# A change to a kernel

A Trainium2 kernel in Tile. Each change is traced through the code before it is run; then its result is given, and at the end why.

## The inputs

From the reference program:

~~~python
D_MODEL = 1024
BATCH = 1
SEQ = 256
DEPTH = 2
CHUNK = 64
Q_BLOCK = 128
EPS = 1e-6
NEG = -1e30
FOX_HEADS = 4
FOX_DIM = 64
DIFF_HEADS = 4
DIFF_QK = 64
DIFF_V = 2 * DIFF_QK
MLA_HEADS = 4
MLA_NOPE = 64
MLA_ROPE = 32
MLA_V = 64
MLA_Q_RANK = 256
MLA_KV_RANK = 128
ROPE_THETA = 10000.0
D_FF = 2816
CONV_W = 3
MIX_WIDTH = FOX_HEADS * FOX_DIM + DIFF_HEADS * DIFF_V + MLA_HEADS * MLA_V
IN_SIZES = (FOX_HEADS * FOX_DIM, FOX_HEADS * FOX_DIM, FOX_HEADS * FOX_DIM, FOX_HEADS,
            DIFF_HEADS * 2 * DIFF_QK, DIFF_HEADS * 2 * DIFF_QK, DIFF_HEADS * DIFF_V,
            MLA_Q_RANK, MLA_KV_RANK, MLA_ROPE)
IN_COLS = sum(IN_SIZES)
RET_HEAD_DIM = 128
RET_WIDTH = D_MODEL // 2
RET_HEADS = RET_WIDTH // RET_HEAD_DIM
HGRN_HEAD_DIM = 128
HGRN_WIDTH = D_MODEL - RET_WIDTH
HGRN_HEADS = HGRN_WIDTH // HGRN_HEAD_DIM
MIX_WIDTH_2 = RET_WIDTH + HGRN_WIDTH
IN_WIDTHS = [RET_WIDTH] * 4 + [HGRN_WIDTH] * 5
IN_COLS_2 = sum(IN_WIDTHS)
RET_CHUNK = 128
HGRN_CHUNK = 64
def setup_inputs(seed=0):
    out = dict(first_inputs(seed))
    for name, value in second_inputs(seed + 1).items():
        if name != "x":
            out[name + "_2"] = value
    return out
def setup_inputs(seed=0):
    import zlib
    import numpy as np
    out = dict(_drawn_inputs(seed))
    spreads = {}
    factors = {'q_norm_g': 8.0,
     'kv_norm_g': 6.026,
     'ret_norm_g_2': 3.542,
     'hgrn_norm_g_2': 3.692,
     'lower_bounds_2': 5.873,
     'norm2_g_2': 2.732,
     'final_norm_g_2': 2.824}
    for name, (base, spread) in spreads.items():
        noise = np.random.default_rng([zlib.crc32(name.encode()), seed]).standard_normal(out[name].shape)
        drawn = base * np.exp(spread * noise) if base else spread * noise
        out[name] = __import__('jax').numpy.asarray(drawn.astype(out[name].dtype))
    for name, factor in factors.items():
        out[name] = (out[name] * factor).astype(out[name].dtype)
    return out
~~~

## The kernel

This version passes the check below. Parts that the changes do not touch are left out, as marked.

~~~python
import math
from contextlib import ExitStack
import numpy as np
import concourse.bass as bass
import concourse.tile as tile
from concourse import mybir
from concourse._compat import with_exitstack
F32 = mybir.dt.float32
F32R = mybir.dt.float32r
U8 = mybir.dt.uint8
AF = mybir.ActivationFunctionType
OP = mybir.AluOpType
AX = mybir.AxisListType
PSUM = bass.MemoryType.PSUM
T = 256
D = 1024
KD = D // 128
DFF = 2816
NEG = -1e30
EPS = 1e-6
BIG = 3.0e38
R_LN1, R_LN2, R_DIFF, R_QN, R_KVN = 0, 16, 32, 34, 38
R_N1, R_N2, R_RET, R_HGRN, R_LB = 40, 56, 72, 80, 88
N_ROWS = 96
# ... lines 25 to 58 left out
def halves(n=2):
    return [(slice(i * 128, i * 128 + 128)) for i in range(n)]
def interleave(dense, chain):
    active, step, ready = [], 0, None
    chain = list(chain)
    if dense:
        ready = dense[0][0]()
    while step < len(dense) or active or chain:
        active = [g() for n, g in chain if n == step] + active
        chain = [(n, g) for n, g in chain if n > step]
        active = [g for g in active if next(g, StopIteration) is not StopIteration]
        if step < len(dense):
            now = ready
            if step + 1 < len(dense):
                ready = dense[step + 1][0]()
            dense[step][1](now)
        step += 1
class Net:
    def __init__(self, ctx, tc, a):
        self.ctx, self.tc, self.nc, self.a = ctx, tc, tc.nc, a
        self.C = self.pool(ctx, "consts")
        self.S = self.pool(ctx, "small", 8)
        self.pa = self.pool(ctx, "pacc", 4, space=PSUM)
        self.pm = self.pool(ctx, "pmm", 4, space=PSUM)
        self.n = 0
    def pool(self, ctx, name, bufs=1, **kw):
        return ctx.enter_context(self.tc.tile_pool(name=name, bufs=bufs, reuse_waits="tile", **kw))
    def nm(self, s):
        self.n += 1
        return f"{s}_{self.n}"
    def til(self, P, shape, tag, bufs=1, dt=F32):
        return P.tile(shape, dt, tag=tag, name=self.nm(tag), bufs=bufs)
    def acc(self):
        return self.pa.tile([128, 512], F32, tag="acc", name=self.nm("acc"))
    def mm(self):
        return self.pm.tile([128, 512], F32, tag="mm", name=self.nm("mm"))
    def small(self, n, tag="sm"):
        return self.S.tile([128, n], F32, tag=f"{tag}{n}", name=self.nm("sm"))
    def col(self, r):
        return self.pc[:, r:r + 1]
    def ring(self, ctx, name, size, **kw):
        self.RAW, self.ring_size, self.ring_next = self.pool(ctx, name, **kw), size, 0
    def raw(self, src, kc, n):
        t = self.RAW.tile([128, kc, n], F32, tag=f"raw{self.ring_next % self.ring_size}", name=self.nm("raw"))
        self.ring_next += 1
        self.nc.sync.dma_start(t, src)
        return t
    def split_w(self, src, kc, n):
        nc = self.nc
        raw = self.raw(src, kc, n)
        u = kc // 2
        parts = []
        for i in range(2):
            h = self.W.tile([128, u, n], F32R, tag="w", name=self.nm("wh"))
            l = self.W.tile([128, u, n], F32R, tag="w", name=self.nm("wl"))
            r = raw[:, i * u:i * u + u]
            nc.scalar.copy(h, r)
            nc.vector.tensor_sub(l, r, h.bitcast(F32))
            parts.append((h, l))
        return lambda k: (parts[k // u][0][:, k % u], parts[k // u][1][:, k % u])
    def split_x(self, h, l, src, scale=None):
        nc = self.nc
        if scale is None:
            nc.scalar.copy(h, src)
            nc.vector.tensor_sub(l, src, h.bitcast(F32))
        else:
            nc.scalar.activation(h, src, AF.Copy, scale=scale)
            nc.vector.scalar_tensor_tensor(l, src, scale, h.bitcast(F32), OP.mult, OP.subtract)
    def mm_T(self, out, w, ft, x, kc=8):
        nc = self.nc
        for k in range(kc):
            wh, wl = w(k)
            xh, xl = x(k)
            a, b = wh[:, ft * 128:ft * 128 + 128], wl[:, ft * 128:ft * 128 + 128]
            nc.tensor.matmul(out, lhsT=a, rhs=xh, start=k == 0, stop=False)
            nc.tensor.matmul(out, lhsT=a, rhs=xl, start=False, stop=False)
            nc.tensor.matmul(out, lhsT=b, rhs=xh, start=False, stop=k == kc - 1)
    def mm_tok(self, out, x, m, w, c0, n, start, stop):
        nc = self.nc
        (wh, wl), (xh, xl) = w, x
        a, b = xh[:, m * 128:m * 128 + 128], xl[:, m * 128:m * 128 + 128]
        nc.tensor.matmul(out, lhsT=a, rhs=wh[:, c0:c0 + n], start=start, stop=False)
        nc.tensor.matmul(out, lhsT=a, rhs=wl[:, c0:c0 + n], start=False, stop=False)
        nc.tensor.matmul(out, lhsT=b, rhs=wh[:, c0:c0 + n], start=False, stop=stop)
    def item_T(self, w_in, c0, X, done):
        def run(w):
            ps = self.acc()
            for ft in range(2):
                self.mm_T(ps[:, ft * T:ft * T + T], w, ft, X)
            done(ps)
        return [(lambda: self.split_w(w_in[:, c0:c0 + 256].rearrange("(k p) c -> p k c", p=128), 8, 256), run)]
    def items_tok(self, w_in, c0, n, X, done):
        acc = []
        def item(kk):
            def run(w):
                if kk == 0:
                    acc.extend(self.acc() for m in range(2))
                for k in range(4):
                    for m in range(2):
                        self.mm_tok(acc[m][:, :n], X(kk * 4 + k), m, w(k), 0, n, kk + k == 0, kk * 4 + k == 7)
                if kk == 1:
                    done(acc)
            return (lambda: self.split_w(w_in[kk * 512:kk * 512 + 512, c0:c0 + n]
                                         .rearrange("(k p) c -> p k c", p=128), 4, n), run)
        return [item(0), item(1)]
    def proj_T(self, w_in, c0, X):
        out = []
        interleave(self.item_T(w_in, c0, X, out.append), [])
        return out[0]
    def proj_tok(self, w_in, c0, n, X):
        out = []
        interleave(self.items_tok(w_in, c0, n, X, out.append), [])
        return out[0]
    def rpow(self, ms, k):
        r = self.small(k)
        self.nc.gpsimd.tensor_tensor(r, ms, self.mhalf[:, :k], OP.pow)
        return r
    def token_rstd(self, m, junk):
        nc = self.nc
        ss = self.small(2, "ss")
        for n in range(2):
            c = slice(n * 512, n * 512 + 512)
            nc.scalar.activation(junk[:, c], self.x[:, m, c], AF.Square, scale=D ** -0.5, accum_out=ss[:, n:n + 1])
        ms = self.small(1)
        nc.vector.scalar_tensor_tensor(ms, ss[:, 0:1], EPS, ss[:, 1:2], OP.add, OP.add)
        return self.rpow(ms, 1)
    def token_norm(self, P):
        nc = self.nc
        xs = self.til(P, [128, 2, D], "xs")
        for m in range(2):
            r = self.token_rstd(m, xs[:, m])
            for n in range(2):
                c = slice(n * 512, n * 512 + 512)
                nc.vector.tensor_scalar(xs[:, m, c], self.x[:, m, c], r, None, OP.mult)
        return xs
    def transposed(self, xs):
        for kk in range(KD // 2):
            ps = self.mm()
            for m in range(2):
                for j in range(2):
                    k = kk * 2 + j
                    self.nc.tensor.transpose(ps[:, j * T + m * 128:j * T + m * 128 + 128],
                                             xs[:, m, k * 128:k * 128 + 128], self.ident)
            for j in range(2):
                yield kk * 2 + j, ps[:, j * T:j * T + T]
    def norm_T(self, P, row):
        xs = self.token_norm(P)
        xh = self.til(P, [128, KD, T], "xh", dt=F32R)
        xl = self.til(P, [128, KD, T], "xl", dt=F32R)
        for k, ps in self.transposed(xs):
            self.split_x(xh[:, k], xl[:, k], ps, self.col(row + k))
        return lambda k: (xh[:, k], xl[:, k])
    def setup(self):
        nc, a, C = self.nc, self.a, self.C
        self.x = C.tile([128, 2, D], F32, name="x_res")
        for m in range(2):
            nc.sync.dma_start(self.x[:, m], a["x"][0, m * 128:m * 128 + 128, :])
        self.ident = C.tile([128, 128], F32, name="ident")
        nc.sync.dma_start(self.ident, a["ident"])
        self.mhalf = C.tile([128, 8], F32, name="mhalf")
        nc.vector.memset(self.mhalf, -0.5)
        self.pc = C.tile([128, N_ROWS], F32, name="pcols")
        with ExitStack() as st:
            R = self.pool(st, "rows")
            rows = R.tile([N_ROWS, 128], F32, name="rows")
            for j, (nme, r) in enumerate((("ln1_g", R_LN1), ("ln2_g", R_LN2), ("diff_norm_g", R_DIFF),
                                          ("q_norm_g", R_QN), ("kv_norm_g", R_KVN), ("norm1_g_2", R_N1),
                                          ("norm2_g_2", R_N2), ("ret_norm_g_2", R_RET), ("hgrn_norm_g_2", R_HGRN),
                                          ("lower_bounds_2", R_LB))):
                s = a[nme].rearrange("l (k p) -> (l k) p", p=128)
                (nc.scalar if j % 2 else nc.sync).dma_start(rows[r:r + s.shape[0]], s)
            ps = self.mm()
            nc.tensor.transpose(ps[:, :N_ROWS], rows, self.ident[:N_ROWS, :N_ROWS])
            nc.vector.tensor_copy(self.pc, ps[:, :N_ROWS])
    def const(self, P, name, shape, dt=F32):
        t = P.tile(shape, dt, name=f"c_{name}")
        self.nc.sync.dma_start(t, self.a[name])
        return t
    def setup_a(self, P):
# ... lines 238 to 244 left out
        lam = P.tile([128, 2, 4, 64], F32, name="lam_in")
        for j, nme in enumerate(("lam_q1", "lam_k1", "lam_q2", "lam_k2")):
            s = a[nme]
            q.dma_start(lam[:, :, j, :], bass.AP(tensor=s.tensor, offset=s.offset, ap=[[0, 128], [64, 2], [1, 64]]))
        fb = a["fgate_b"]
        self.fb = P.tile([128, 2, 4], F32, name="fgate_b")
        q.dma_start(self.fb, bass.AP(tensor=fb.tensor, offset=fb.offset, ap=[[0, 128], [4, 2], [1, 4]]))
        pr = P.tile([128, 2, 2, 64], F32, name="lam_pr")
        lv = lam.rearrange("p l (a b) d -> p l a b d", b=2)
        nc.vector.tensor_tensor(pr, lv[:, :, :, 0, :], lv[:, :, :, 1, :], OP.mult)
        sm = P.tile([128, 4], F32, name="lam_s")
        nc.vector.tensor_reduce(sm, pr.rearrange("p l a d -> p (l a) d"), AX.X, OP.add)
        ex = P.tile([128, 4], F32, name="lam_e")
        nc.scalar.activation(ex, sm, AF.Exp)
        exv = ex.rearrange("p (l a) -> p l a", a=2)
        self.lam = P.tile([128, 2], F32, name="lam")
        nc.vector.tensor_sub(self.lam, exv[:, :, 0], exv[:, :, 1])
        self.dg = P.tile([128, 2], F32, name="diff_g")
# ... lines 263 to 266 left out
    def setup_conv(self, P, A):
        nc, a = self.nc, self.a
        self.cv = P.tile([128, 2, 4, 44], F32, name="conv_cols")
        ps = self.mm()
        for l in range(2):
            crow = self.X.tile([44, 4, 128], F32, tag="xs", name=self.nm("crow"))
            nc.gpsimd.dma_start(crow[:, 0:3, :], a["conv_w"][l].rearrange("w (t p) -> t w p", p=128))
            nc.gpsimd.dma_start(crow[:, 3, :], a["conv_b"][l].rearrange("(t p) -> t p", p=128))
            for j in range(4):
                c = (l * 4 + j) * 44
                nc.tensor.transpose(ps[:, c:c + 44], crow[:, j, :], self.ident[:44, :44])
        nc.vector.tensor_copy(self.cv.rearrange("p a b c -> p (a b c)"), ps[:, :352])
    def softmax(self, A, ps, bias, tag):
        nc = self.nc
        ns = self.til(A, [128, 384], "ns", 3)
        mx = self.small(2, "mx")
        p = self.til(A, [128, 384], "p" + tag, 4 if tag == "0" else 3)
        rs = self.small(2, "rs")
        for m, (c, n) in enumerate(((0, 128), (128, 256))):
            nc.vector.tensor_tensor_reduce(ns[:, c:c + n], ps[:, c:c + n], bias[:, c:c + n], -1.0, BIG,
                                           OP.add, OP.min, accum_out=mx[:, m:m + 1])
            nc.scalar.activation(p[:, c:c + n], ns[:, c:c + n], AF.Exp, bias=mx[:, m:m + 1], scale=-1.0,
                                 accum_out=rs[:, m:m + 1])
        return p, rs
    def transpose_p(self, A, p):
        nc = self.nc
        ps = self.mm()
        for b in range(3):
            nc.tensor.transpose(ps[:, b * 128:b * 128 + 128], p[:, b * 128:b * 128 + 128], self.ident)
        pt = self.til(A, [128, 384], "pt", 3)
        nc.scalar.copy(pt, ps[:, :384])
        return pt
    def mixer_a(self, i, A, CA):
        nc, a = self.nc, self.a
        w_in = a["w_in"][i]
        X = self.norm_T(self.X, R_LN1 + i * 8)
        tile_ = lambda shape, tag, bufs=1, dt=F32: self.til(A, shape, tag, bufs, dt)
        QT = ((0, 128), (128, 256))
        o_pairs = {}
        def pair(k0):
            if k0 not in o_pairs:
                o_pairs[k0] = (self.til(self.X, [128, 2, T], "oh", 3, F32R), self.til(self.X, [128, 2, T], "ol", 3, F32R))
            return o_pairs[k0]
        wq = tile_([128, 2, 384], "wq")
        nc.sync.dma_start(wq, a["w_uq"][i].rearrange("(k p) c -> p k c", p=128))
# ... lines 312 to 316 left out
        kT = A.tile([96, 4, T], F32, tag="kT", name=self.nm("kT"))
        qT = A.tile([96, 4, T], F32, tag="qT", name=self.nm("qT"))
# ... lines 319 to 335 left out
        def latent():
# ... lines 337 to 349 left out
            for m in range(2):
# ... lines 351 to 356 left out
                self.rope_a_apply(A, qs[:, m, :, 64:96], pv[:, :, 64:96], 1, m, 4)
            for hh in range(2):
                ps = self.mm()
                for j in range(2):
                    nc.tensor.matmul(ps[0:64, j * T:j * T + T], lhsT=wkv[:, 2 * hh + j, 0, :], rhs=ckvT, start=True,
                                     stop=True)
                nc.scalar.copy(kT[0:64, 2 * hh:2 * hh + 2].rearrange("p a b -> p (a b)"), ps[0:64])
            yield
            for hh in range(2):
                ps = self.mm()
                for j in range(2):
                    for m in range(2):
                        c = (j * 2 + m) * 128
                        nc.tensor.transpose(ps[0:96, c:c + 128], qs[:, m, 2 * hh + j], self.ident)
                nc.vector.tensor_copy(qT[:, 2 * hh:2 * hh + 2].rearrange("p a b -> p (a b)"), ps[0:96])
            ps = self.mm()
            for m in range(2):
                nc.tensor.matmul(ps[:, m * 256:m * 256 + 256], lhsT=ckvT[:, m * 128:m * 128 + 128],
                                 rhs=wkv[:, :, 1, :], start=True, stop=True)
            nc.vector.tensor_copy(vm.rearrange("p a b -> p (a b)"), ps)
        dq, dk = tile_([128, 4, T], "dq"), tile_([128, 4, T], "dk")
        dv = tile_([128, 2, 512], "dv")
        def to_sb(dst, scale):
            return lambda ps: nc.scalar.activation(dst.rearrange("p a b -> p (a b)"), ps, AF.Copy, scale=scale)
        def dv_in(acc):
            for m in range(2):
                nc.scalar.copy(dv[:, m], acc[m])
            if i == 0:
                self.setup_conv(CA, A)
# ... lines 386 to 388 left out
        def fv_in(acc):
            for m in range(2):
                nc.vector.tensor_copy(fv[:, m], acc[m][:, :260])
        def fqk_in(dst, scale):
            def done(ps):
                for ft in range(2):
                    for j in range(2):
                        b = slice(64 * j, 64 * j + 64)
                        nc.scalar.activation(dst[b, 2 * ft + j], ps[b, ft * T:ft * T + T], AF.Copy, scale=scale)
            return done
        def gates():
            z, e = tile_([128, 2, 4], "z"), tile_([128, 2, 4], "e")
            nc.vector.tensor_tensor(z, fv[:, :, 256:260], self.fb[:, None, i, :].to_broadcast([128, 2, 4]), OP.add)
            nc.scalar.activation(e, z, AF.Abs)
            nc.scalar.activation(e, e, AF.Exp, scale=-1.0)
            nc.scalar.activation(e, e, AF.Ln, bias=1.0)
            nc.vector.tensor_scalar(z, z, 0.0, None, OP.min)
            nc.vector.tensor_sub(nlf, e, z)
            wc = self.til(self.X, [128, 2, 4, 128], "xs")
            nc.gpsimd.memset(wc, 0.0)
            for s in range(2):
                for pr in range(2):
                    for j in range(2):
                        base, b = 64 * (1 - j), s * 2 + pr
                        nc.gpsimd.tensor_copy(wc[:, :, b, base + s], nlf[:, :, 2 * pr + j])
                        nc.gpsimd.memset(wc[0:1, 0, b, base + 1 - s:base + 2 - s], -1.0 if s == 0 else 1.0)
            yield
            for s, dst in ((0, fk), (1, fq)):
                for pr in range(2):
                    ps = self.mm()
                    for m in range(2):
                        nc.tensor.matmul(ps[:, :T], lhsT=wc[:, m, s * 2 + pr], rhs=self.tri[:, m], start=m == 0,
                                         stop=m == 1)
                    for j in range(2):
                        b = slice(64 * (1 - j), 64 * (1 - j) + 64)
                        nc.vector.tensor_copy(dst[b, 2 * pr + j], ps[b, :T])
        def attend(k0, pr, q, k, bias, v):
            hs = (2 * pr, 2 * pr + 1)
            sm = []
            for h in hs:
                ps = self.mm()
                nc.tensor.matmul(ps[:, 0:128], lhsT=q(h)[:, 0:128], rhs=k(h)[:, 0:128], start=True, stop=True)
                nc.tensor.matmul(ps[:, 128:384], lhsT=q(h)[:, 128:256], rhs=k(h), start=True, stop=True)
                sm.append(self.softmax(A, ps, bias, "0"))
            yield
            pts = []
            for p, rs in sm:
                ri = self.small(2)
                nc.vector.reciprocal(ri, rs)
                for m, (c, n) in enumerate(QT):
                    nc.vector.tensor_scalar(p[:, c:c + n], p[:, c:c + n], ri[:, m:m + 1], None, OP.mult)
                pts.append(self.transpose_p(A, p))
            yield
            po = self.mm()
            for kb in range(2):
                for j, h in enumerate(hs):
                    nc.tensor.matmul(po[64 * j:64 * j + 64, kb * 128:T], lhsT=v(kb, h),
                                     rhs=pts[j][:, 2 * kb * 128:2 * kb * 128 + T - kb * 128],
                                     start=kb == 0, stop=kb == 1, tile_position=(0, 64 * j))
            oh, ol = pair(k0)
            self.split_x(oh[:, pr], ol[:, pr], po[:, :T])
        def attend_diff(h):
            P2 = []
            for j in range(2):
                ps = self.mm()
                qT_, kT_ = dq[64 * j:64 * j + 64, h], dk[64 * j:64 * j + 64, h]
                nc.tensor.matmul(ps[:, 0:128], lhsT=qT_[:, 0:128], rhs=kT_[:, 0:128], start=True, stop=True)
                nc.tensor.matmul(ps[:, 128:384], lhsT=qT_[:, 128:256], rhs=kT_, start=True, stop=True)
                P2.append(self.softmax(A, ps, self.alibi[:, h], str(j)))
            yield
            (p1, r1), (p2, r2) = P2
            i1, i2 = self.small(2), self.small(2)
            nc.vector.reciprocal(i1, r1)
            nc.vector.reciprocal(i2, r2)
            nc.vector.tensor_scalar(i2, i2, self.lam[:, i:i + 1], None, OP.mult)
            for m, (c, n) in enumerate(QT):
                nc.vector.tensor_scalar(p2[:, c:c + n], p2[:, c:c + n], i2[:, m:m + 1], None, OP.mult)
                nc.vector.scalar_tensor_tensor(p1[:, c:c + n], p1[:, c:c + n], i1[:, m:m + 1], p2[:, c:c + n],
                                               OP.mult, OP.subtract)
            pt = self.transpose_p(A, p1)
            yield
            po = self.mm()
            v = lambda m: dv[:, m, h * 128:h * 128 + 128]
            nc.tensor.matmul(po[:, 0:128], lhsT=pt[:, 0:128], rhs=v(0), start=True, stop=True)
            nc.tensor.matmul(po[:, 128:256], lhsT=pt[:, 128:256], rhs=v(0), start=True, stop=False)
            nc.tensor.matmul(po[:, 128:256], lhsT=pt[:, 256:384], rhs=v(1), start=False, stop=True)
            ss = self.small(2, "ss")
            od = tile_([128, 2, 128], "od", 2)
            for m in range(2):
                nc.scalar.activation(od[:, m], po[:, m * 128:m * 128 + 128], AF.Square, scale=128.0 ** -0.5,
                                     accum_out=ss[:, m:m + 1])
            nc.vector.tensor_copy(od.rearrange("p a b -> p (a b)"), po[:, :T])
            ms = self.small(2)
            nc.vector.tensor_scalar(ms, ss, EPS, None, OP.add)
            r = self.rpow(ms, 2)
            yield
            for m in range(2):
                nc.vector.tensor_scalar(od[:, m], od[:, m], r[:, m:m + 1], None, OP.mult)
            ps = self.mm()
            for m in range(2):
                nc.tensor.transpose(ps[:, m * 128:m * 128 + 128], od[:, m], self.ident)
            oh, ol = pair(2 + h // 2 * 2)
            self.split_x(oh[:, h % 2], ol[:, h % 2], ps[:, :T], self.dg[:, i:i + 1])
        mla = lambda pr: attend(6, pr, lambda h: qT[:, h], lambda h: kT[:, h], self.cmask,
                                lambda m, h: vm[:, m, h * 64:h * 64 + 64])
        fox = lambda pr: attend(0, pr, lambda h: fq[:, h], lambda h: fk[:, h], self.fmask,
                                lambda m, h: fv[:, m, h * 64:h * 64 + 64])
        dense = self.items_tok(w_in, 2308, 416, X, latent_in) + self.items_tok(w_in, 1796, 512, X, dv_in)
        for half in range(2):
            hs = slice(2 * half, 2 * half + 2)
            dense += self.item_T(w_in, 772 + 256 * half, X, to_sb(dq[:, hs], 0.125))
            dense += self.item_T(w_in, 1284 + 256 * half, X, to_sb(dk[:, hs], 1.0))
        dense += self.items_tok(w_in, 512, 260, X, fv_in)
        dense += self.item_T(w_in, 0, X, fqk_in(fq, 0.125)) + self.item_T(w_in, 256, X, fqk_in(fk, 1.0))
        dense += self.items_out(a["w_o"][i], pair, (6, 2, 4, 0))
        interleave(dense, [(2, latent)] + [(6 + pr, lambda pr=pr: mla(pr)) for pr in range(2)] +
                   [(7 + h, lambda h=h: attend_diff(h)) for h in range(4)] + [(10, gates)] +
                   [(12 + pr, lambda pr=pr: fox(pr)) for pr in range(2)])
    def items_out(self, w, pair, order):
        acc = []
        def item(j, k0):
            def run(ws):
                if j == 0:
                    acc.extend([self.acc() for n in range(2)] for m in range(2))
                oh, ol = pair(k0)
                self.tok_block(acc, lambda k: (oh[:, k], ol[:, k]), ws, j == 0, j == len(order) - 1)
            return (lambda: self.split_w(w[k0 * 128:k0 * 128 + 256, :].rearrange("(k p) c -> p k c", p=128), 2, D), run)
        return [item(j, k0) for j, k0 in enumerate(order)]
    def tok_block(self, acc, X, W, first, last):
        nc = self.nc
        if not last:
            for k in range(2):
                for m in range(2):
                    for n in range(2):
                        self.mm_tok(acc[m][n], X(k), m, W(k), n * 512, 512, first and k == 0, False)
            return
        for m in range(2):
            for n in range(2):
                for k in range(2):
                    self.mm_tok(acc[m][n], X(k), m, W(k), n * 512, 512, False, k == 1)
                xv = self.x[:, m, n * 512:n * 512 + 512]
                nc.vector.tensor_add(xv, xv, acc[m][n])
    def rope_a_apply(self, A, dst, src, which, m, nh):
        nc = self.nc
        tab = self.rope_a[:, which, m]
        bc = lambda c0, n: tab[:, None, c0:c0 + n].to_broadcast([128, nh, n])
        t = self.til(A, [128, nh, 32], f"rope{nh}", 2)
        nc.vector.tensor_tensor(t[:, :, 0:16], src[:, :, 16:32], bc(32, 16), OP.mult)
        nc.vector.tensor_tensor(t[:, :, 16:32], src[:, :, 0:16], bc(48, 16), OP.mult)
        nc.vector.tensor_tensor(dst, src, bc(0, 32), OP.mult)
        nc.vector.tensor_add(dst, dst, t)
    def ff_a(self, i, A):
        nc, a = self.nc, self.a
        w_up, w_down = a["w_up"][i], a["w_down"][i]
        X = self.norm_T(self.X, R_LN2 + i * 8)
        acc = [[self.acc() for n in range(2)] for m in range(2)]
        NB, LAG = DFF // 256, 2
        def up(b):
            ps, y = [], []
            for s in range(2):
                w = self.split_w(w_up[:, s * DFF + b * 256:s * DFF + b * 256 + 256]
                                 .rearrange("(k p) c -> p k c", p=128), 8, 256)
                ps.append(self.mm())
                for j in range(2):
                    self.mm_T(ps[s][:, j * T:j * T + T], w, j, X)
                y.append(self.til(A, [128, 2, T], f"y{s}", 2))
                for j in range(2):
                    ft = s * 22 + b * 2 + j
                    cw = lambda r: self.cv[:, i, r, ft:ft + 1]
                    pj, yj = ps[s][:, j * T:j * T + T], y[s][:, j]
                    nc.scalar.activation(yj, pj, AF.Identity, bias=cw(3), scale=cw(2))
                    for d in (1, 2):
                        nc.vector.scalar_tensor_tensor(yj[:, d:], pj[:, :T - d], cw(2 - d), yj[:, d:],
                                                       OP.mult, OP.add)
            hh = self.til(A, [128, 2, T], "hh", LAG + 1, F32R)
            hl = self.til(A, [128, 2, T], "hl", LAG + 1, F32R)
            nc.scalar.activation(y[0], y[0], AF.Silu)
            nc.vector.tensor_mul(y[1], y[0], y[1])
            self.split_x(hh, hl, y[1])
            return lambda k: (hh[:, k], hl[:, k])
        def down(b, H):
            w = self.split_w(w_down[b * 256:b * 256 + 256, :].rearrange("(k p) c -> p k c", p=128), 2, D)
            self.tok_block(acc, H, w, b == 0, b == NB - 1)
        H = {}
        for b in range(NB + LAG):
            if b < NB:
                H[b] = up(b)
            if b >= LAG:
                down(b - LAG, H.pop(b - LAG))
    def final_norm(self, P, g):
        nc = self.nc
        t = self.til(P, [128, 2, D], "xs")
        nc.gpsimd.dma_start(t[:, 0], bass.AP(tensor=g.tensor, offset=g.offset, ap=[[0, 128], [1, D]]))
        for m in range(2):
            r = self.token_rstd(m, t[:, 1])
            for n in range(2):
                c = slice(n * 512, n * 512 + 512)
                nc.vector.scalar_tensor_tensor(self.x[:, m, c], self.x[:, m, c], r, t[:, 0, c], OP.mult, OP.mult)
    def setup_b(self, P):
        nc = self.nc
        self.rope_b = self.const(P, "rope_b", [128, 2, T])
        self.perm = self.const(P, "perm", [128, 128])
        self.decay = self.const(P, "decay", [128, 4, 384])
        self.iota32 = self.const(P, "iota32", [128, 32])
        self.wr = P.tile([128, 2, KD, 16], F32, name="w_router")
        for l in range(2):
            nc.sync.dma_start(self.wr[:, l], self.a["w_router_2"][l].rearrange("(k p) e -> p k e", p=128))
        self.level = P.tile([128, 7, 128], U8, name="level")
        with ExitStack() as s:
            Q = self.pool(s, "level_rows")
            nc.vector.tensor_copy(self.level, self.const(Q, "level", [128, 7, 128]))
        lb = [self.pc[:, R_LB + 4 * l:R_LB + 4 * l + 4] for l in range(2)]
        mx = self.small(4)
        nc.vector.tensor_tensor(mx, lb[0], lb[1], OP.max)
        e = P.tile([128, 2, 4], F32, name="lb_e")
        for l in range(2):
            nc.vector.tensor_sub(e[:, l], lb[l], mx)
        nc.scalar.activation(e, e, AF.Exp)
        s = self.small(4)
        nc.vector.tensor_add(s, e[:, 0], e[:, 1])
        nc.vector.reciprocal(s, s)
        for l in range(2):
            nc.vector.tensor_mul(e[:, l], e[:, l], s)
        self.lb = P.tile([128, 4], F32, name="lb")
        nc.vector.tensor_add(self.lb, e[:, 0], e[:, 1])
        nc.vector.tensor_sub(self.lb, self.lb, e[:, 0])
        self.omlb = P.tile([128, 4], F32, name="omlb")
        nc.vector.tensor_scalar(self.omlb, self.lb, -1.0, 1.0, OP.mult, OP.add)
    def mixer_b(self, i, A):
        nc, a = self.nc, self.a
        w_in = a["w_in_2"][i]
        X = self.norm_T(self.X, R_N1 + i * 8)
        tile_ = lambda shape, tag, bufs=1, dt=F32: self.til(A, shape, tag, bufs, dt)
        cs = 128.0 ** -0.5
        TS = halves()
        o_pairs = {}
        def pair(k0):
            if k0 not in o_pairs:
                o_pairs[k0] = (self.til(self.X, [128, 2, T], "oh", 3, F32R), self.til(self.X, [128, 2, T], "ol", 3, F32R))
            return o_pairs[k0]
        ZQ, ZK = tile_([128, 2, 4, T], "ZQ"), tile_([128, 2, 4, T], "ZK")
        F = [tile_([128, 2, 4, T >> j], f"F{j % 2}") for j in range(7)]
        q2, ks = tile_([128, 4, T], "q2"), tile_([128, 4, T], "ks")
        AT = tile_([128, 2, 4, T], "AT")
        o = []
        def f_in(d, half):
            hs = slice(2 * half, 2 * half + 2)
            def done(ps):
                pv = ps.rearrange("p (h t) -> p h t", h=2)
                nc.scalar.activation(F[0][:, d, hs], pv, AF.Sigmoid)
                nc.scalar.activation(ZK[:, 1 - d, hs], pv, AF.Sigmoid, scale=-1.0)
                if i > 0:
                    for h in (2 * half, 2 * half + 1):
                        nc.vector.tensor_scalar(F[0][:, d, h], F[0][:, d, h], self.omlb[:, h:h + 1],
                                                self.lb[:, h:h + 1], OP.mult, OP.add)
                        nc.vector.tensor_scalar(ZK[:, 1 - d, h], ZK[:, 1 - d, h], self.omlb[:, h:h + 1], None,
                                                OP.mult)
            return done
        def q_in(half):
            hs = slice(2 * half, 2 * half + 2)
            def done(ps):
                sg = tile_([128, 512], "sg", 2)
                nc.scalar.activation(sg, ps, AF.Sigmoid)
                nc.gpsimd.tensor_tensor(ks[:, hs], ZK[:, 0, hs], ZK[:, 1, hs], OP.add)
                nc.vector.scalar_tensor_tensor(q2[:, hs].rearrange("p a b -> p (a b)"), ps, cs, sg, OP.mult, OP.mult)
                nc.vector.tensor_tensor(ZQ[:, :, hs], F[0][:, :, hs], q2[:, None, hs].to_broadcast([128, 2, 2, T]),
                                        OP.mult)
            return done
        def zview(z, off, n, step):
            zz = z.rearrange("p d h t -> p (d h t)")[:, off:off + 1]
            return bass.AP(tensor=zz.tensor, offset=zz.offset,
                           ap=[list(zz.ap[0]), [step + 4 * T, 2], [2 * step, n // (2 * step)], [1, step]])
        def recurrence():
            for m in range(2):
                ps = self.mm()
                for h in range(4):
                    nc.tensor.matmul(ps[:, h * 128:h * 128 + 128], lhsT=ks[:, h, TS[m]], rhs=q2[:, h, TS[m]],
                                     start=True, stop=True)
                nc.scalar.copy(AT[:, m, :, TS[m]], ps.rearrange("p (h t) -> p h t", h=4))
            for j in range(7):
                h_ = 1 << j
                iv = lambda v: v.rearrange("p (n two r) -> p two n r", two=2, r=h_)
                KC = tile_([128, 4, T], "KC", 2)
                nc.scalar.copy(iv(KC.rearrange("p h t -> p (h t)")), zview(ZK, 0, 4 * T, h_))
                for m in range(2):
                    ps = self.mm()
                    for h in range(4):
                        nc.tensor.matmul(iv(ps[:, h * 128:h * 128 + 128]), lhsT=KC[:, h, TS[m]],
                                         rhs=zview(ZQ, h * T + m * 128, 128, h_), start=True, stop=True)
                    nc.vector.copy_predicated(AT[:, m, :, TS[m]],
                                              self.level[:, None, j, :].to_broadcast([128, 4, 128]),
                                              ps.rearrange("p (h t) -> p h t", h=4))
                nh = 4 * T // (2 * h_)
                Fv = F[j].rearrange("p d h (n two) -> p d (h n) two", two=2)
                Qv = ZQ.rearrange("p d h t -> p d (h t)").rearrange("p d (n two r) -> p d n two r", two=2, r=h_)
                Kv = ZK.rearrange("p d h t -> p d (h t)").rearrange("p d (n two r) -> p d n two r", two=2, r=h_)
                for eng, dst, f in ((nc.gpsimd, Kv[:, 0, :, 0, :], Fv[:, 1, :, 1:2]),
                                    (nc.vector, Kv[:, 1, :, 1, :], Fv[:, 0, :, 0:1]),
                                    (nc.vector, Qv[:, 0, :, 0, :], Fv[:, 0, :, 1:2]),
# ... lines 688 to 693 left out
            for m in range(2):
                ps = self.mm()
                for h in range(4):
                    nc.tensor.matmul(ps[:, h * 128:h * 128 + 128], lhsT=ZK[:, m, h, TS[m]],
                                     rhs=ZQ[:, 1 - m, h, TS[1 - m]], start=True, stop=True)
                nc.scalar.copy(AT[:, m, :, TS[1 - m]], ps.rearrange("p (h t) -> p h t", h=4))
        def recurrence_out():
# ... lines 701 to 714 left out
        def recurrence_gate():
            for m in range(2):
                nc.vector.tensor_mul(o[0][:, m], o[0][:, m], val["hg"][:, m])
            yield
            for pr in range(2):
                ps = self.mm()
                oh, ol = pair(4 + 2 * pr)
                for j in range(2):
                    for m in range(2):
                        nc.tensor.transpose(ps[:, j * T + m * 128:j * T + m * 128 + 128],
                                            o[0][:, m, (2 * pr + j) * 128:(2 * pr + j) * 128 + 128], self.ident)
                    self.split_x(oh[:, j], ol[:, j], ps[:, j * T:j * T + T], self.col(R_HGRN + 4 * i + 2 * pr + j))
        rq, rk = tile_([128, 4, T], "rq"), tile_([128, 4, T], "rk")
        val = {}
        def rope_in(dst):
            def done(ps):
                raw = tile_([128, 512], "sg", 2)
                nc.scalar.copy(raw, ps)
                sw = self.mm()
                nc.tensor.matmul(sw, lhsT=self.perm, rhs=raw, start=True, stop=True)
                bc = lambda r: self.rope_b[:, None, r].to_broadcast([128, 2, T])
                tmp = tile_([128, 2, T], "tmp", 2)
                nc.vector.tensor_tensor(tmp, sw.rearrange("p (h t) -> p h t", h=2), bc(1), OP.mult)
                nc.vector.tensor_tensor(dst, raw.rearrange("p (h t) -> p h t", h=2), bc(0), OP.mult)
                nc.vector.tensor_add(dst, dst, tmp)
            return done
        def copy_in(name, tag):
            def done(acc):
                dst = val[name] = tile_([128, 2, 512], tag)
                for m in range(2):
                    nc.scalar.copy(dst[:, m], acc[m])
            return done
        def silu_in(name, tag):
            def done(acc):
                dst = val[name] = tile_([128, 2, 512], tag)
                for m in range(2):
                    nc.scalar.activation(dst[:, m], acc[m], AF.Sigmoid)
                    nc.vector.tensor_mul(dst[:, m], dst[:, m], acc[m])
            return done
        def retention(h):
            ps = self.mm()
            for s in range(2):
                nc.tensor.matmul(ps[:, s * T:s * T + T], lhsT=rk[:, h, TS[s]], rhs=rq[:, h], start=True, stop=True)
            ra = tile_([128, 2, T], "tmp", 2)
            for s in range(2):
# ... lines 760 to 780 left out
            for m in range(2):
                nc.tensor.transpose(ps[:, TS[m]], od[:, m], self.ident)
            oh, ol = pair(h // 2 * 2)
            self.split_x(oh[:, h % 2], ol[:, h % 2], ps[:, :T], self.col(R_RET + 4 * i + h))
        dense = []
        for d, c0 in ((1, 2560), (0, 3072)):
# ... lines 787 to 794 left out
        dense += self.items_tok(w_in, 1536, 512, X, silu_in("rg", "rg"))
        dense += self.items_tok(w_in, 3584, 512, X, copy_in("hv", "ks"))
        dense += self.items_tok(w_in, 4096, 512, X, silu_in("hg", "q2"))
        dense += self.items_out(a["w_out_2"][i], pair, (0, 2, 4, 6))
        interleave(dense, [(6, recurrence)] + [(14 + h, lambda h=h: retention(h)) for h in range(4)] +
                   [(17, recurrence_out), (18, recurrence_gate)])
    def experts(self, i, A):
        nc, a = self.nc, self.a
        tile_ = lambda shape, tag, bufs=1, dt=F32: self.til(A, shape, tag, bufs, dt)
        gc = lambda k: self.col(R_N2 + i * 8 + k)
        TS = halves()
        wr = self.wr[:, i]
        xs = self.token_norm(self.X)
        xT = self.til(self.X, [128, KD, T], "xe")
        for k, ps in self.transposed(xs):
            if k % 2:
                nc.scalar.activation(xT[:, k], ps, AF.Copy, scale=gc(k))
            else:
                nc.vector.tensor_scalar(xT[:, k], ps, gc(k), None, OP.mult)
        lp = self.mm()
        for k in range(KD):
            nc.tensor.matmul(lp[0:16, :T], lhsT=wr[:, k], rhs=xT[:, k], start=k == 0, stop=k == KD - 1)
        lT = A.tile([16, T], F32, tag="wk", name=self.nm("lT"))
# ... lines 818 to 822 left out
        nmx = self.small(2, "mx")
        nc.vector.tensor_reduce(nmx, lv, AX.X, OP.max, negate=True)
        af = tile_([128, 2, 16], "af")
        rs = self.small(2, "rs")
# ... lines 827 to 834 left out
        e16 = lambda tag, n=T: A.tile([16, n], F32, tag=tag, name=self.nm(tag))
# ... lines 836 to 847 left out
        nc.vector.tensor_scalar(pos.rearrange("p m e -> p (m e)"), ps[:, :32], -1.0, None, OP.add)
        oh = self.til(self.X, [128, 2, 16, 32], "onehot", dt=F32R)
        for m in range(2):
            nc.vector.tensor_tensor(oh[:, m], self.iota32[:, None, :].to_broadcast([128, 16, 32]),
                                    pos[:, m, :, None].to_broadcast([128, 16, 32]), OP.is_equal)
        xsh = self.til(self.X, [128, 2, D], "xh", dt=F32R)
# ... lines 854 to 858 left out
        for k in range(KD):
            ps = self.mm()
            for m in range(2):
                for s, x_ in enumerate((xsh, xsl)):
                    nc.tensor.matmul(ps, lhsT=x_[:, m, k * 128:k * 128 + 128],
                                     rhs=oh[:, m].rearrange("p e s -> p (e s)"), start=m + s == 0,
                                     stop=m + s == 2)
            if k % 2:
                nc.scalar.activation(xe[:, k], ps, AF.Copy, scale=gc(k))
            else:
                nc.vector.tensor_scalar(xe[:, k], ps, gc(k), None, OP.mult)
        pa = self.til(self.X, [128, 2, 16, 32], "xs")
        for m in range(2):
            nc.vector.tensor_tensor(pa[:, m], oh[:, m].bitcast(F32), af[:, m, :, None].to_broadcast([128, 16, 32]),
                                    OP.mult)
        gt = tile_([128, 4, T], "gt")
# ... lines 875 to 879 left out
        wg, wu, wd = a["w_gate_2"][i], a["w_up_2"][i], a["w_down_2"][i]
        def product(w, rows, lhs, acc, first, last):
            tl = [self.raw(w[e0:e0 + 2, rows, :].rearrange("e p f -> p e f"), 2, 1024) for e0 in (4 * g, 4 * g + 2)]
            for n in range(2):
                for e in range(4):
                    nc.tensor.matmul(acc[n][32 * e:32 * e + 32], lhsT=lhs(e),
                                     rhs=tl[e // 2][:, e % 2, n * 512:n * 512 + 512], start=first, stop=last,
                                     tile_position=(0, 32 * e))
        for g in range(4):
            G = [self.acc() for n in range(2)]
            U = [self.acc() for n in range(2)]
            for k in range(KD):
                rows = slice(k * 128, k * 128 + 128)
                xl = lambda e: xe[:, k, (4 * g + e) * 32:(4 * g + e) * 32 + 32]
                product(wg, rows, xl, G, k == 0, k == KD - 1)
                product(wu, rows, xl, U, k == 0, k == KD - 1)
# ... lines 896 to 906 left out
            Y = [self.mm() for n in range(2)]
            for f in range(8):
                product(wd, slice(f * 128, f * 128 + 128), lambda e: hT[:, f, 32 * e:32 * e + 32], Y, f == 0, f == 7)
            ye = tile_([128, 1024], "ye")
            for n in range(2):
                nc.scalar.copy(ye[:, n * 512:n * 512 + 512], Y[n])
            for m in range(2):
                for n in range(2):
                    ps = self.mm()
                    nc.tensor.matmul(ps, lhsT=gt[:, g, TS[m]], rhs=ye[:, n * 512:n * 512 + 512], start=True, stop=True)
                    xv = self.x[:, m, n * 512:n * 512 + 512]
                    nc.vector.tensor_add(xv, xv, ps)
    def weight_pools(self, ctx, name):
        self.ring(ctx, f"raw_{name}", 3, side="right")
        self.W = self.pool(ctx, f"split_{name}", 12, side="right")
    def run(self, out):
        nc = self.nc
        self.setup()
        with ExitStack() as sw:
            self.weight_pools(sw, "a")
            with ExitStack() as s:
                CA = self.pool(s, "consts_a")
                for i in range(2):
                    with ExitStack() as s2:
                        A = self.pool(s2, f"mix_a{i}")
                        self.X = self.pool(s2, f"mix_ax{i}")
                        self.mixer_a(i, A, CA)
                    with ExitStack() as s2:
                        A = self.pool(s2, f"ff_a{i}")
                        self.X = self.pool(s2, f"ff_ax{i}")
                        self.ff_a(i, A)
            s = self.ctx
            CB = self.pool(s, "consts_b")
            self.setup_b(CB)
            with ExitStack() as s2:
                self.final_norm(self.pool(s2, "norm_a"), self.a["final_g"])
            self.run_mixer_b(0)
        self.run_experts(0)
        with ExitStack() as sw:
            self.weight_pools(sw, "b")
            self.run_mixer_b(1)
        self.run_experts(1)
        with ExitStack() as s2:
            self.final_norm(self.pool(s2, "norm_b"), self.a["final_norm_g_2"])
        for m in range(2):
            nc.sync.dma_start(out[0, m * 128:m * 128 + 128], self.x[:, m])
    def run_mixer_b(self, i):
        with ExitStack() as s:
            A = self.pool(s, f"mix_b{i}")
            self.X = self.pool(s, f"mix_bx{i}")
            self.mixer_b(i, A)
    def run_experts(self, i):
        with ExitStack() as s:
            self.ring(s, f"raw_e{i}", 15)
            A = self.pool(s, f"exp_{i}")
            self.X = self.pool(s, f"exp_x{i}", side="right")
            self.experts(i, A)
@with_exitstack
def tile_kernel(ctx: ExitStack, tc: tile.TileContext, a, out):
    Net(ctx, tc, a).run(out)
_INS = ['x', 'ln1_g', 'w_in', 'fgate_b', 'lam_q1', 'lam_k1', 'lam_q2', 'lam_k2', 'diff_norm_g', 'q_norm_g', 'w_uq',
        'kv_norm_g', 'w_ukv', 'w_o', 'ln2_g', 'w_up', 'conv_w', 'conv_b', 'w_down', 'final_g', 'norm1_g_2', 'w_in_2',
        'ret_norm_g_2', 'hgrn_norm_g_2', 'w_out_2', 'lower_bounds_2', 'norm2_g_2', 'w_router_2', 'w_gate_2',
        'w_up_2', 'w_down_2', 'final_norm_g_2']
_OUT = ((1, 256, 1024), 'float32')
def kernel(**inputs):
    import concourse.bacc as _bacc
    from concourse.bass_utils import run_bass_kernel_spmd as _run
    nc = _bacc.Bacc("TRN2", target_bir_lowering=False, num_devices=1)
    arrays, args = {}, {}
    given = {name: np.ascontiguousarray(inputs[name]) for name in _INS}
    given.update(host_constants())
    for name, v in given.items():
        key = f"in_{name}_dram"
        arrays[key] = v
        args[name] = nc.dram_tensor(key, v.shape, mybir.dt.from_np(v.dtype), kind="ExternalInput").ap()
    out = nc.dram_tensor("out_0_dram", _OUT[0], mybir.dt.from_np(np.dtype(_OUT[1])), kind="ExternalOutput").ap()
    with tile.TileContext(nc, schedule_with_timeline_sim=True) as tc:
        tile_kernel(tc, args, out)
    r = _run(nc, [arrays], core_ids=[0])
    return r.results[0]["out_0_dram"]
~~~

## The check

Each version is built for the chip and then run in the instruction-level simulator with its race detector on. The run must end, and the outputs must be finite and agree with the reference within bounds. A version can fail by a data race, a semaphore race, a deadlock, NaN or inf, wrong values, a read of memory that it has not written, or a refusal by the build. The simulator fills memory that was never written with NaN and refuses most reads of bytes that still belong to an earlier tile. Tile gives a tile its slot at its first write; tiles of one tag take their slots in the order in which the code first writes them, while other ready work may be reordered; a deadlock over slots is found when the kernel is built.

## Change 1, to the kernel above

~~~diff
--- before.py
+++ after.py
@@ -506,26 +506,30 @@
                    [(12 + pr, lambda pr=pr: fox(pr)) for pr in range(2)])
     def items_out(self, w, pair, order):
         acc = []
-        def item(j, k0):
+        def weights(k0):
+            return self.split_w(w[k0 * 128:k0 * 128 + 256, :].rearrange("(k p) c -> p k c", p=128), 2, D)
+        def item(j):
+            last = j == len(order) - 2
+            ks = order[j:] if last else order[j:j + 1]
             def run(ws):
                 if j == 0:
                     acc.extend([self.acc() for n in range(2)] for m in range(2))
-                oh, ol = pair(k0)
-                self.tok_block(acc, lambda k: (oh[:, k], ol[:, k]), ws, j == 0, j == len(order) - 1)
-            return (lambda: self.split_w(w[k0 * 128:k0 * 128 + 256, :].rearrange("(k p) c -> p k c", p=128), 2, D), run)
-        return [item(j, k0) for j, k0 in enumerate(order)]
-    def tok_block(self, acc, X, W, first, last):
-        nc = self.nc
+                self.tok_block(acc, [(pair(k0), w_) for k0, w_ in zip(ks, ws)], j == 0, last)
+            return (lambda: [weights(k0) for k0 in ks], run)
+        return [item(j) for j in range(len(order) - 1)]
+    def tok_block(self, acc, blocks, first, last):
+        nc = self.nc
+        prods = [((h[:, k], l[:, k]), w(k)) for (h, l), w in blocks for k in range(2)]
         if not last:
-            for k in range(2):
+            for j, (x, w) in enumerate(prods):
                 for m in range(2):
                     for n in range(2):
-                        self.mm_tok(acc[m][n], X(k), m, W(k), n * 512, 512, first and k == 0, False)
+                        self.mm_tok(acc[m][n], x, m, w, n * 512, 512, first and j == 0, False)
             return
         for m in range(2):
             for n in range(2):
-                for k in range(2):
-                    self.mm_tok(acc[m][n], X(k), m, W(k), n * 512, 512, False, k == 1)
+                for j, (x, w) in enumerate(prods):
+                    self.mm_tok(acc[m][n], x, m, w, n * 512, 512, False, j == len(prods) - 1)
                 xv = self.x[:, m, n * 512:n * 512 + 512]
                 nc.vector.tensor_add(xv, xv, acc[m][n])
     def rope_a_apply(self, A, dst, src, which, m, nh):
@@ -565,16 +569,15 @@
             nc.scalar.activation(y[0], y[0], AF.Silu)
             nc.vector.tensor_mul(y[1], y[0], y[1])
             self.split_x(hh, hl, y[1])
-            return lambda k: (hh[:, k], hl[:, k])
-        def down(b, H):
-            w = self.split_w(w_down[b * 256:b * 256 + 256, :].rearrange("(k p) c -> p k c", p=128), 2, D)
-            self.tok_block(acc, H, w, b == 0, b == NB - 1)
+            return hh, hl
+        def weights(b):
+            return self.split_w(w_down[b * 256:b * 256 + 256, :].rearrange("(k p) c -> p k c", p=128), 2, D)
         H = {}
-        for b in range(NB + LAG):
-            if b < NB:
-                H[b] = up(b)
+        for b in range(NB):
+            H[b] = up(b)
             if b >= LAG:
-                down(b - LAG, H.pop(b - LAG))
+                self.tok_block(acc, [(H.pop(b - LAG), weights(b - LAG))], b == LAG, False)
+        self.tok_block(acc, [(H[b], weights(b)) for b in (NB - 2, NB - 1)], False, True)
     def final_norm(self, P, g):
         nc = self.nc
         t = self.til(P, [128, 2, D], "xs")
~~~

### Trace

**Step 1. The diff, hunk by hunk.**
- `items_out`: four entries become three. The last entry carries two blocks, `ks = order[j:]`, and makes two `split_w` calls (pool `split_*`, tag `w`, 12 slots; ring `raw0..raw2`).
- `tok_block`: takes a list of blocks. `prods` flattens them, and the start and stop flags go by index into `prods`. It touches four `acc` banks and tiles `oh`/`ol`.
- `ff_a`: `up` returns `(hh, hl)`. The last two down blocks are merged into one call after the loop. It touches tags `hh`/`hl` (3 slots) and `w`.

**Step 2. items_out indices.** `order` has length 4, so j runs over 0, 1, 2. For j=0, `ks=(6,)` and `last` is false. For j=1, `ks=(2,)`. For j=2, `last = j == 2` is true and `ks=(4,0)`. All four blocks are covered once. `ws` is a list from `[weights(k0) for k0 in ks]`, and `zip(ks, ws)` pairs them correctly. Every call that produces a block has a matching form.

**Step 3. Accumulation flags.** Entry 0 has `first` true, so `start` is set at `j == 0` only, once per bank `acc[m][n]`, on the first of three matmuls in `mm_tok`. The last call has `start=False` throughout and `stop` at `j == 3`. The Trainium skill's PSUM page says that the first matmul of a group clears the written bits over its bank and that later ones accumulate. Each `acc[m][n]` has its own 2 KiB bank, so no group clears another. The flags hold.

**Step 4. Do 12 slots of tag `w` suffice?** One `split_w` writes 4 tiles. For `kc=2, n=1024`, a tile is 1*1024*4 = 4096 bytes; for `kc=8, n=256` it is 4*256*4 = 4096. The slot size does not grow. In `interleave`, the load of entry step+1 precedes the run of entry step. Before the last entry, 4 tiles are held by the current entry and 8 are being written, which makes 12. The 8 new ones take the slots of the two entries before, whose matmuls are written earlier and depend on nothing later. No cycle arises. The raw ring holds one tile per `split_w`, each read by its own splits right away, so three tags suffice.

**Step 5. ff_a.** NB = 2816/256 = 11 and LAG = 2. For b=0 and b=1, only `up` runs. At b=2, `up(2)` is followed by block 0 with `b == LAG` true, so the start flag is set. At a middle trip, b=6, block 4 is popped after `up(6)`. At b=10, block 8 runs. Blocks 9 and 10 then run in the final call with `last` true. At most 3 `hh` tiles live at once: at b=10 these are 8, 9 and 10. The final call needs 8 `w` tiles out of 12. `weights(b)` for both blocks is written before the matmuls and needs only the release of earlier weights. All 11 blocks are summed, each `hh` and `hl` is written by `split_x` before its use, and this part closes.

**Step 6. Does one fewer entry move a read in mixer_a ahead of its writer?** The dense entries are as follows:

- latent: 0, 1
- dv: 2, 3
- dq/dk, twice: 4 to 7
- fv: 8, 9
- fq: 10
- fk: 11
- items_out: formerly 12 to 15, now 12, 13, 14

Within a step, `interleave` first advances each active generator once, a newly started one included, then calls `dense[step][1](now)`.

**Step 7. Writers of the pairs.** `attend` has two `yield`s, so it takes three advances; `self.split_x(oh[:, pr], ol[:, pr], po[:, :T])` is in the third. `attend_diff` has three `yield`s, and its `split_x` is in the fourth advance.

| generator | starts | writes pair at |
|---|---|---|
| mla 0, 1 | 6, 7 | 8, 9 (pair 6) |
| diff 0, 1 | 7, 8 | 10, 11 (pair 2) |
| diff 2, 3 | 9, 10 | 12, 13 (pair 4) |
| fox 0 | 12 | 14 (pair 0, column 0) |
| fox 1 | 13 | 15 (pair 0, column 1) |

Before the change, the reads were pair 6 at 12, pair 2 at 13, pair 4 at 14 and pair 0 at 15. Fox 1 finished at step 15 just ahead of the run.

**Step 8. Reads after the change.** Step 12 reads pair 6 and step 13 reads pair 2, both complete. Step 14 reads pairs 4 and 0. Pair 4 is complete since 13. At step 14, fox 0 makes its third advance and writes `oh[:, 0]` and `ol[:, 0]` of pair 0. Fox 1 makes only its second advance: the scaling of `p` and `transpose_p`, then `yield`. The run then builds `prods`, whose fourth entry is `(h[:, 1], l[:, 1])` of pair 0, and issues matmuls with `lhsT` from it. Its writer comes at step 15, where the loop goes on because `active` is not empty. By then the products are already written in the code.

**Step 9. Can dependency tracking repair the order?** The dependencies are taken from accesses in the order the code traces them. The matmul comes first and the `split_x` of fox 1 second, so the edge makes that write wait for the read. It does not put the write before the read.

**Step 10. What is in those bytes?** Tag `oh` has 3 slots and four pairs exist: 6, 2, 4, 0. Pair 0 takes its slot at the first write, by fox 0 in step 14, after the release of an earlier pair's tile. Half `[:, 1]` has had no write under the new tile, so the bytes still belong to the earlier pair. The simulator refuses such a read. It is not a slot deadlock: the earlier pair's last reader is at step 12.

**Step 11. mixer_b.** The entries built in its dense loop are partly left out, so the exact steps of its pairs cannot be set down. The mixer_a case stands on printed lines and is met earlier, at i=0.

**Step 12. Forecast.** The flags, slot counts and feed-forward part hold up. The fault is that the merged last entry runs at step 14 while the second half of pair 0 is written at step 15. It is certain on every schedule, because the dependency points from the read to the later write. The expected first failure is a read, by the output projection of the first mixer, of `oh[:, 1]`/`ol[:, 1]` bytes never written under that tile. Wrong sums would be the consequence only if that read were let through.

Verdict before the run: it reads memory that it has not written, or goes out of bounds (chance of passing: 3 in 100).

### Result

The version read memory that it had not written, or went out of bounds.

~~~text
RuntimeError: Attempt to read data for sbuf tensor oh_308_1451 (id: 257) accessed memory that's potentially conflicting with
  - oh_162_852 (line 90, id: 148)
~~~

## Trying a fix

Steps 8 and 10 found this fault. The reader is `oh_308_1451` (id 257), pair 0, whose half `[:, 1]` fox 1 writes only at step 15. The bytes still belong to `oh_162_852` (id 148, line 90), an earlier tile of tag `oh`, likely pair 6.

~~~diff
--- before.py
+++ after.py
@@ -504,5 +504,5 @@
         interleave(dense, [(2, latent)] + [(6 + pr, lambda pr=pr: mla(pr)) for pr in range(2)] +
                    [(7 + h, lambda h=h: attend_diff(h)) for h in range(4)] + [(10, gates)] +
-                   [(12 + pr, lambda pr=pr: fox(pr)) for pr in range(2)])
+                   [(12, lambda pr=pr: fox(pr)) for pr in range(2)])
     def items_out(self, w, pair, order):
         acc = []
~~~

Both fox generators start at step 12, after `fk` is filled at 11, and write both halves of pair 0 at 14 ahead of the merged read. Four `pt` tiles meet three slots; the fourth waits on fox 0's products, which need neither late tile, so no cycle shows. Tag `p0` needs exactly its four. In `mixer_b` one advance writes pairs 4 and 6, in time for the old read of pair 4. A hidden slot deadlock is the remaining risk. Chance of passing: 89 in 100.

The patched version passed the check.

The run confirms that the patched version builds and agrees with the reference in the simulator; it was not run on a chip. The patch cures the fault: both halves of pair 0 are written before the merged read, which stays merged. It gives up the one-step stagger between the two fox generators. Removing one `yield` from `attend` would also bring fox 1's write to step 14, untested.

## Why change 1 failed

The deciding rule comes from the code and from how Tile orders work. `interleave` advances each generator once per step before the dense run. Tile orders by accesses as traced, so the later write waits for the read and cannot supply it. Before the change, a separate fourth entry at step 15 protected the read of pair 0. On a chip the matmul would take stale attention data and give wrong sums (not run); the harm follows from the code.

The trace in hindsight. The forecast was right, and by the real cause. Steps 7 and 8 decided it, and their step counts hold when recounted. Step 11 left `mixer_b` open because of left-out lines. The patched version leaves that mixer as it was in the failing version and passes, so its merged entry is sound under this check. The same pass settles the weight slots, the flags and `ff_a`, which it shares with the failing version.

To carry over. When entries of a step-driven schedule are merged or removed, tabulate for each tile the step of its last write and of its first read; an entry that moves one step earlier can read a half-written tile, and Tile's dependencies will not put the later write first.
